# A change to a kernel

A Trainium2 kernel in Tile for eight cores. Each change is traced through the code before it is run; then its result is given, and at the end why.

## The inputs

From the reference program:

~~~python
D_MODEL = 2048
BATCH = 1
SEQ = 256
DEPTH = 2
HEAD_DIM = 128
D_ATT = D_MODEL // 2
N_HEADS_ATT = D_ATT // HEAD_DIM
Q_BLOCK = 128
D_SC = D_MODEL // 4
N_GROUPS_SC = 4
SC_WIDTH = 3
D_CF = D_MODEL // 4
N_GROUPS_CF = 4
CF_WIDTH = 31
N_BRANCH = 3
D_FF = 4 * D_MODEL
N_IN = 3 * D_ATT + 3 * D_SC + 2 * D_CF + N_BRANCH * D_MODEL
RMS_EPS = 1e-6
LN_EPS = 1e-5
kernel_name = 'gated_parallel_hybrid_sb_conv_block'
_drawn_inputs = setup_float32
def setup_float32(seed: int = 0) -> dict:
    key = jax.random.key(0)
    ks = jax.random.split(key, 20)
    f32 = jnp.float32
    def nrm(k, shape, fan_in):
        return jax.random.normal(k, shape, f32) * (fan_in ** -0.5)
    def gain(k, shape):
        return jnp.ones(shape, f32) + 0.02 * jax.random.normal(k, shape, f32)
    return {
        'x': jax.random.normal(ks[0], (BATCH, SEQ, D_MODEL), f32),
        'ln_mix_pre': gain(ks[1], (DEPTH, D_MODEL)),
        'ln_mix_post': gain(ks[2], (DEPTH, D_MODEL)),
        'ln_mlp_pre': gain(ks[3], (DEPTH, D_MODEL)),
        'ln_mlp_post': gain(ks[4], (DEPTH, D_MODEL)),
        'w_in': nrm(ks[5], (DEPTH, D_MODEL, N_IN), D_MODEL),
        'conv_a_w': nrm(ks[6], (DEPTH, SC_WIDTH, D_SC), SC_WIDTH),
        'proj_a': nrm(ks[7], (DEPTH, D_SC, D_MODEL), D_SC),
        'proj_b': nrm(ks[8], (DEPTH, D_ATT, D_MODEL), D_ATT),
        'conv_c_w': nrm(ks[9], (DEPTH, CF_WIDTH, D_CF), CF_WIDTH),
        'conv_c_b': 0.02 * jax.random.normal(ks[10], (DEPTH, D_CF), f32),
        'norm_c_g': gain(ks[11], (DEPTH, D_CF)),
        'norm_c_b': 0.02 * jax.random.normal(ks[12], (DEPTH, D_CF), f32),
        'proj_c': nrm(ks[13], (DEPTH, D_CF, D_MODEL), D_CF),
        'w_o': nrm(ks[14], (DEPTH, D_MODEL, D_MODEL), D_MODEL),
        'w_up': nrm(ks[15], (DEPTH, D_MODEL, D_FF), D_MODEL),
        'w_down': nrm(ks[16], (DEPTH, D_FF, D_MODEL), D_FF),
    }
def setup_float32(seed=0):
    import zlib
    import numpy as np
    out = dict(_drawn_inputs(seed))
    spreads = {}
    factors = {'ln_mix_post': 2.741,
     'ln_mlp_pre': 3.016,
     'ln_mlp_post': 9.884,
     'norm_c_g': 5.07,
     'norm_c_b': 5.972}
    for name, (base, spread) in spreads.items():
        noise = np.random.default_rng([zlib.crc32(name.encode()), seed]).standard_normal(out[name].shape)
        drawn = base * np.exp(spread * noise) if base else spread * noise
        out[name] = __import__('jax').numpy.asarray(drawn.astype(out[name].dtype))
    for name, factor in factors.items():
        out[name] = (out[name] * factor).astype(out[name].dtype)
    return out
def setup_inputs():
    return {k: jnp.asarray(v).astype(jnp.bfloat16) for k, v in setup_float32(0).items()}
~~~

## The kernel

This version passes the check below.

~~~python
import concourse.bass as bass
from concourse import mybir
BF = mybir.dt.bfloat16
F32 = mybir.dt.float32
ALU = mybir.AluOpType
ACT = mybir.ActivationFunctionType
C8 = ("core_a", "core_b", "hbm")
GROUPS = [list(range(8))]
DEPTH = 2
WINDOW = 2
FLIGHT_NS = 3500
MM = 0.064
RMS_EPS = 1e-6
LN_EPS = 1e-5
SCALE = 128 ** -0.5
def input_shard_spec():
    return {
        "proj_a": (None, None, C8),
        "proj_b": (None, None, C8),
        "proj_c": (None, None, C8),
        "w_o": (None, C8, None),
        "w_up": (None, None, C8),
        "w_down": (None, C8, None),
        "conv_a_w": (None, None, C8),
        "conv_c_w": (None, None, C8),
        "conv_c_b": (None, C8),
        "norm_c_g": (None, C8),
        "norm_c_b": (None, C8),
    }
class Order:
    def __init__(self):
        self.t, self.dma, self.at, self.todo, self.count = 0.0, 4.0, {}, [], 0
    def step(self, name, prio, deps, cost, *fns):
        for i, fn in enumerate(fns):
            this = name if i + 1 == len(fns) else f"{name}/{i}"
            self.todo.append((prio, self.count, this, deps, cost / len(fns), fn))
            self.count += 1
            deps = [(this, 0.0)]
        self.todo.sort(key=lambda s: s[:2])
    def load(self, name, cost):
        self.dma = max(self.dma, self.t) + cost
        self.at[name] = self.dma + 1.0
    def exchange(self, name, delay, cost=1.5):
        busy = self.dma > self.t + delay
        self.dma = max(self.dma, self.t + delay) + cost
        self.at[name] = self.t + delay + (2.0 if busy else 0.0) + cost + 1.8
    def run(self):
        while self.todo:
            best, best_at = None, None
            for s in self.todo:
                if any(d not in self.at for d, _ in s[3]):
                    continue
                at = max([self.at[d] + lag for d, lag in s[3]] + [0.0])
                if at <= self.t:
                    best, best_at = s, self.t
                    break
                if best is None or at < best_at:
                    best, best_at = s, at
            self.todo.remove(best)
            self.t = max(self.t, best_at) + best[4]
            self.at[best[2]] = self.t
            best[5]()
class Kernel:
    def __init__(self, tc, ins, outs, pools):
        self.tc, self.nc, self.ins, self.out = tc, tc.nc, ins, outs[0]
        self.const, self.wp, self.wk, self.psb, self.psg, self.pss = pools
        self.hist = []
        self.od = Order()
        self.w = {}
        self.pid = self.nc.sync.partition_id()
    def wload(self, out, in_):
        inst = self.nc.sync.dma_start(out=out, in_=in_)
        if len(self.hist) >= WINDOW:
            self.tc.add_manual_dep(
                inst.ins,
                self.hist[-WINDOW].ins.name,
                mybir.DependencyInfo(mybir.DependencyClass.Sync, mybir.DependencyReason.DATA),
                reason="bound the loads in flight",
            )
        self.hist.append(inst)
    def load_x(self):
        nc = self.nc
        self.xs = []
        self.xf = [self.const.tile([128, 256], F32, name=f"xf{h}") for h in range(2)]
        for h in range(2):
            xb = self.const.tile([128, 256], BF, name=f"xb{h}")
            nc.sync.dma_start(
                out=xb[:],
                in_=self.ins["x"][0, bass.ds(self.pid * 16 + h * 128, 16), :].rearrange(
                    "t (q c) -> (t q) c", q=8
                ),
            )
            self.xs.append(xb)
    def load_gains(self, names, l, eng=None):
        for n in names:
            t = self.const.tile([128, 256], BF, name=f"{n}{l}")
            src = self.ins[n][l, :].rearrange("(q c) -> q c", q=8).partition_broadcast(16)
            (eng or self.nc.sync).dma_start(out=t[:], in_=src)
            self.gain[n, l] = t[:]
    def constants(self):
        nc, const = self.nc, self.const
        g = nc.gpsimd
        self.eps = const.tile([128, 2], F32, name="eps")
        g.memset(self.eps[:, 0:1], RMS_EPS)
        g.memset(self.eps[:, 1:2], LN_EPS)
        self.ident = const.tile([128, 128], BF, name="ident")
        g.memset(self.ident[:], 0.0)
        g.affine_select(out=self.ident[:], in_=self.ident[:], compare_op=ALU.not_equal, fill=1.0,
                        base=0, pattern=[[-1, 128]], channel_multiplier=1)
        self.blk = const.tile([128, 128], F32, name="blk")
        g.memset(self.blk[:], 1.0 / 2048)
        b3 = self.blk[:].rearrange("p (a b) -> p a b", b=8)
        g.affine_select(out=b3, in_=b3, compare_op=ALU.is_ge, fill=0.0, base=0,
                        pattern=[[-8, 16], [0, 8]], channel_multiplier=1)
        g.affine_select(out=b3, in_=b3, compare_op=ALU.is_ge, fill=0.0, base=7,
                        pattern=[[8, 16], [0, 8]], channel_multiplier=-1)
        self.ones = const.tile([128, 128], BF, name="ones")
        g.memset(self.ones[:], 1.0)
        self.sum1 = const.tile([128, 16], F32, name="sum1")
        g.memset(self.sum1[:], 1.0)
        self.avg = const.tile([128, 128], F32, name="avg")
        g.memset(self.avg[:], 1.0 / (512 * 16))
        self.tri = const.tile([128, 128], BF, name="tri")
        g.affine_select(out=self.tri[:], in_=self.ones[:], compare_op=ALU.is_gt, fill=0.0, base=0,
                        pattern=[[-1, 128]], channel_multiplier=1)
        self.msk = const.tile([128, 128], BF, name="msk")
        g.affine_select(out=self.msk[:], in_=self.ones[:], compare_op=ALU.is_gt, fill=0.0, base=0,
                        pattern=[[1, 128]], channel_multiplier=-1)
        id2 = const.tile([128, 64], BF, name="id2")
        g.memset(id2[:], 0.0)
        for base in (0, -64):
            g.affine_select(out=id2[:], in_=id2[:], compare_op=ALU.not_equal, fill=1.0,
                            base=base, pattern=[[-1, 64]], channel_multiplier=1)
        self.id2 = id2
    def load_chan(self):
        st = self.const.tile([74, 2, 64], BF, name="stg")
        lo = 0
        for n in ("conv_c_w", "conv_a_w"):
            rows = DEPTH * self.ins[n].shape[1]
            src = self.ins[n].rearrange("l k c -> (l k) c")
            self.nc.sync.dma_start(out=st[lo:lo + rows], in_=src.unsqueeze(1).broadcast_to([rows, 2, 64]))
            lo += rows
        for n in ("conv_c_b", "norm_c_g", "norm_c_b"):
            src = self.ins[n][:, :].unsqueeze(1).broadcast_to([DEPTH, 2, 64])
            self.nc.sync.dma_start(out=st[lo:lo + DEPTH], in_=src)
            lo += DEPTH
        self.stg = st
    def conv_setup(self):
        nc, const = self.nc, self.const
        pt = self.pss.tile([128, 74], BF, name="pt_c", tag="s")
        nc.tensor.transpose(pt[:], self.stg[:].rearrange("p h c -> p (h c)"), self.ident[0:74, 0:74])
        sc = const.tile([128, 74], F32, name="sc")
        nc.vector.tensor_copy(sc[:], pt[:])
        neg = const.tile([128, 4], F32, name="neg")
        nc.vector.tensor_scalar(out=neg[:], in0=sc[:, 70:74], scalar1=-1.0, scalar2=None, op0=ALU.mult)
        out = []
        for l in range(DEPTH):
            c0 = 31 * l
            wpair = const.tile([128, 16], BF, name=f"wpair{l}")
            nc.vector.memset(wpair[:], 0.0)
            nc.vector.tensor_copy(wpair[64:128, :], sc[64:128, c0:c0 + 31:2])
            nc.vector.tensor_copy(wpair[0:64, 0:15], sc[0:64, c0 + 1:c0 + 31:2])
            diag = const.tile([128, 16, 128], BF, name=f"diag{l}")
            nc.gpsimd.memset(diag[:, :, 0:64], 0.0)
            nc.vector.tensor_tensor(
                out=diag[:, :, 64:128],
                in0=self.id2[:].unsqueeze(1).broadcast_to([128, 16, 64]),
                in1=wpair[:].unsqueeze(2).broadcast_to([128, 16, 64]),
                op=ALU.mult,
            )
            ubuf = const.tile([128, 288], BF, name=f"ubuf{l}")
            nc.gpsimd.memset(ubuf[:], 0.0)
            pbuf = const.tile([64, 258], F32, name=f"pbuf{l}")
            nc.gpsimd.memset(pbuf[:], 0.0)
            col = lambda i: sc[:, i:i + 1]
            out.append(dict(
                diag=diag, ubuf=ubuf, pbuf=pbuf,
                kT=const.tile([128, 2, 128], BF, name=f"kT{l}"),
                vt=const.tile([128, 2, 128], BF, name=f"vt{l}"),
                aw=[col(62 + 3 * l + i) for i in range(3)], cb=col(68 + l), g=col(70 + l), b=col(72 + l),
                ng=neg[:, l:l + 1], nb=neg[:, 2 + l:3 + l],
            ))
        return out
    def tile_load(self, l, name, shape, parts):
        t = self.wp.tile(shape, BF, name=f"w_{name}", tag=f"w_{name}")
        cost = 0.0
        for at, src, us in parts:
            self.wload(t[at], src)
            cost += us
        self.w[l, name] = t
        self.od.load(f"w{l}{name}", cost)
    def load_s(self, l, name):
        w = self.ins["w_in"]
        cols = {"s2": (3584, 5120), "s1": (3072, 4608), "s3": (4096,)}[name]
        parts = []
        for i, lo in enumerate(cols):
            src = w[l, :, bass.ds(self.pid * 64 + lo, 64)].rearrange("(k p) c -> p k c", p=128)
            parts.append(((slice(None), slice(None), slice(64 * i, 64 * i + 64)), src, 1.5))
        self.tile_load(l, name, [128, 16, 64 * len(cols)], parts)
    def load_qkv(self, l, name):
        lo = 1024 * "qkv".index(name)
        src = self.ins["w_in"][l, :, bass.ds(self.pid * 128 + lo, 128)].rearrange("(k p) c -> p k c", p=128)
        self.tile_load(l, name, [128, 16, 128], [((slice(None),), src, 2.9)])
    def load_gate(self, l, b):
        w = self.ins["w_in"]
        for kh in range(2):
            src = w[l, 1024 * kh:1024 * kh + 1024, bass.ds(self.pid * 256 + 5632 + 2048 * b, 256)]
            self.tile_load(l, f"g{b}{kh}", [128, 8, 256], [((slice(None),), src.rearrange("(k p) c -> p k c", p=128), 1.6)])
    def load_proj(self, l):
        ins = self.ins
        self.tile_load(l, "pb", [128, 8, 256], [((slice(None),), ins["proj_b"][l].rearrange("(r p) c -> p r c", p=128), 1.6)])
        self.tile_load(l, "ac", [128, 8, 256], [
            ((slice(0, 64),), ins["proj_a"][l].rearrange("(r p) c -> p r c", p=64), 0.8),
            ((slice(64, 128),), ins["proj_c"][l].rearrange("(r p) c -> p r c", p=64), 0.8),
        ])
    def load_wo(self, l):
        for m in range(2):
            self.tile_load(l, f"o{m}", [128, 2048], [((slice(None),), self.ins["w_o"][l, 128 * m:128 * m + 128, :], 1.6)])
    def load_up(self, l, c):
        for kh in range(2):
            src = self.ins["w_up"][l, 1024 * kh:1024 * kh + 1024, 256 * c:256 * c + 256]
            self.tile_load(l, f"u{c}{kh}", [128, 8, 256], [((slice(None),), src.rearrange("(k p) c -> p k c", p=128), 1.6)])
    def load_dn(self, l, m):
        self.tile_load(l, f"d{m}", [128, 2048], [((slice(None),), self.ins["w_down"][l, 128 * m:128 * m + 128, :], 1.6)])
    def allgather(self, dst, src, stream):
        with self.tc.collective(replica_groups=GROUPS, shared_outs=[dst[:]], sems=1, stream=stream) as cc:
            inc = cc.remote_dma_broadcast_einops(dst[:], src[:], remote_sem=cc.sems[0], repeat="R p f -> S p R f")
            cc.wait_inc(cc.sems[0], inc, acquire=[dst[:]], expected_ns=FLIGHT_NS)
    def square_sum(self, x):
        junk = self.wk.tile([128, 256], F32, name="junk")
        ss = self.wk.tile([128, 1], F32, name="ss")
        self.nc.scalar.activation(out=junk[:], in_=x[:], func=ACT.Square, accum_out=ss[:])
        return ss
    def rstd(self, ss):
        nc = self.nc
        st = self.pss.tile([128, 1], F32, name="st", tag="s")
        nc.tensor.matmul(st[:], lhsT=self.blk[:], rhs=ss[:], start=True, stop=True)
        rs = self.wk.tile([128, 1], F32, name="rs")
        nc.scalar.activation(out=rs[:], in_=st[:], func=ACT.Ln, bias=self.eps[:, 0:1])
        nc.scalar.activation(out=rs[:], in_=rs[:], func=ACT.Exp, scale=-0.5)
        return rs
    def prenorm(self, key, h, gain, deps):
        nc, od = self.nc, self.od
        x = self.xs[h]
        xg = self.wk.tile([128, 256], F32, name="xg")
        ss = self.square_sum(x)
        nc.vector.tensor_tensor(out=xg[:], in0=x[:], in1=gain, op=ALU.mult)
        hn = self.wk.tile([128, 256], BF, name="hn")
        def norm():
            rs = self.rstd(ss)
            nc.vector.tensor_scalar(out=hn[:], in0=xg[:], scalar1=rs[:], scalar2=None, op0=ALU.mult)
        def turn():
            pt = self.pss.tile([128, 2, 128], BF, name="pt", tag="s")
            for j in range(2):
                nc.tensor.transpose(pt[:, j, :], hn[:, 128 * j:128 * j + 128], self.ident[:])
            hs = self.wk.tile([128, 256], BF, name="hs")
            nc.vector.tensor_copy(
                hs[:].rearrange("p (j q t) -> p j q t", j=2, q=8),
                pt[:].rearrange("p j (t q) -> p j q t", q=8),
            )
            hT = self.wk.tile([128, 8, 256], BF, name=f"hT{h}")
            self.allgather(hT, hs, f"h{h}")
            self.hT[key] = hT
            od.exchange(f"{key}", 0.5)
        od.step(f"{key}n", 0, deps, 0.1, norm)
        od.step(f"{key}t", 0, [(f"{key}n", 1.25)], 0.2, turn)
    def reduce_norm(self, key, h, src, gain, then, delay):
        nc, od = self.nc, self.od
        got = self.wk.tile([128, 8, 256], BF, name=f"got{h}", tag=f"ex{h}")
        with self.tc.collective(replica_groups=GROUPS, shared_outs=[got[:]], sems=1, stream=f"r{h}") as cc:
            inc = cc.remote_dma_broadcast_einops(
                got[:], src[:].rearrange("p (q c) -> p q c", q=8), remote_sem=cc.sems[0],
                rearrange="R (S t) q c -> S (t q) R c")
            cc.wait_inc(cc.sems[0], inc, acquire=[got[:]], expected_ns=FLIGHT_NS)
        od.exchange(f"{key}g", delay)
        state = {}
        def total():
            ps = self.psg.tile([128, 256], F32, name="ps_r", tag="g")
            for r in range(8):
                nc.tensor.matmul(ps[:], lhsT=self.ident[:], rhs=got[:, r, :], start=r == 0, stop=r == 7)
            state["ss"] = self.square_sum(ps)
            state["og"] = og = self.wk.tile([128, 256], F32, name="og")
            nc.vector.tensor_tensor(out=og[:], in0=ps[:], in1=gain, op=ALU.mult)
        def norm():
            rs = self.rstd(state["ss"])
            xn = self.wk.tile([128, 256], BF, name=f"xl{h}") if then is None else self.xf[h]
            nc.vector.scalar_tensor_tensor(out=xn[:], in0=state["og"][:], scalar=rs[:], in1=self.xs[h][:], op0=ALU.mult, op1=ALU.add)
            self.xs[h] = xn
            if then is None:
                self.store(h)
            else:
                self.prenorm(then[0], h, then[1], [(f"{key}p", 1.85)])
        if then is None:
            od.step(f"{key}w", 99 + 100 * DEPTH, [(f"{key}s", 0.0)], 0.0, lambda: self.keep_warm(36))
        od.at[f"{key}s"] = od.t
        od.step(f"{key}r", 0, [(f"{key}g", 0.0)], 1.0, total)
        od.step(f"{key}p", 0, [(f"{key}r", 0.85)], 0.1, norm)
    @staticmethod
    def ktile(hT, k):
        q, j = k // 2, k % 2
        return hT[:, :, j * 128 + q * 16:j * 128 + q * 16 + 16]
    def postnorm(self, h, ps, gain, last=False):
        nc = self.nc
        og = self.wk.tile([128, 256], F32, name="og")
        nc.vector.tensor_tensor(out=og[:], in0=ps[:], in1=gain, op=ALU.mult)
        rs = self.rstd(ps)
        xn = self.wk.tile([128, 256], BF, name=f"xl{h}") if last else self.xf[h]
        nc.vector.scalar_tensor_tensor(out=xn[:], in0=og[:], scalar=rs[:], in1=self.xs[h][:], op0=ALU.mult, op1=ALU.add)
        self.xs[h] = xn
    def sigmoid_of_neg(self, e):
        self.nc.scalar.activation(out=e, in_=e, func=ACT.Ln, bias=1.0)
        self.nc.scalar.activation(out=e, in_=e, func=ACT.Exp, scale=-1.0)
    def keep_warm(self, n):
        ps = self.pss.tile([128, 128], F32, name="ps_w", tag="s")
        for _ in range(n):
            self.nc.tensor.matmul(ps[:], lhsT=self.ident[:], rhs=self.ident[:], start=True, stop=True)
    def feat(self, l, name, hk, then, m=128):
        S = {}
        def half(kh):
            def fn():
                if kh == 0:
                    S["ps"] = self.psb.tile([128, 128], F32, name=f"ps_{name}", tag="b")
                for k in range(8 * kh, 8 * kh + 8):
                    self.nc.tensor.matmul(S["ps"][0:m], lhsT=self.w[l, name][:, k, :], rhs=self.ktile(self.hT[hk], k),
                                          start=k == 0, stop=k == 15)
                if kh:
                    then(S["ps"])
            return fn
        return half(0), half(1)
    def wide(self, l, w, hk, name, then):
        S = {}
        def part(m, kh):
            def fn():
                if (m, kh) == (0, 0):
                    S["ps"] = self.psg.tile([128, 2, 128], F32, name=name, tag="g")
                for k in range(8):
                    self.nc.tensor.matmul(S["ps"][:, m, :], lhsT=self.w[l, f"{w}{kh}"][:, k, 128 * m:128 * m + 128],
                                          rhs=self.ktile(self.hT[hk], 8 * kh + k), start=(kh, k) == (0, 0), stop=(kh, k) == (1, 7))
                if (m, kh) == (1, 1):
                    then(S["ps"])
            return fn
        return [part(m, kh) for m in range(2) for kh in range(2)]
    def mixer_in(self, l, h):
        nc, wk, od, L = self.nc, self.wk, self.od, self.chan[l]
        K = f"{l}{h}"
        hk = f"H{l}{h}"
        P = slice(64, 128)
        p0, u0, n = 128 * h, 30 + 128 * h, h + 1
        mul = lambda out, a, b: nc.vector.tensor_tensor(out=out, in0=a, in1=b, op=ALU.mult)
        S = {}
        new = lambda name, shape, dt=F32, **kw: S.setdefault(name, wk.tile(shape, dt, name=f"{name}{h}", **kw))
        def reload(name):
            if h == 1 and l + 1 < DEPTH:
                (self.load_s if name[0] == "s" else self.load_qkv)(l + 1, name)
        def s2(ps):
            sg, u3 = new("sg", [128, 128], tag="sg"), new("u3", [64, 128], tag="u3")
            nc.scalar.activation(out=sg[P], in_=ps[P], func=ACT.Exp, scale=-1.0)
            self.sigmoid_of_neg(sg[P])
            nc.vector.tensor_copy(u3[:], ps[0:64])
            reload("s2")
        def s1(ps):
            S["s1"] = ps
            mul(L["ubuf"][P, u0:u0 + 128], ps[P], S["sg"][P])
            nc.vector.tensor_copy(L["ubuf"][0:64, u0 - 1:u0 + 127], L["ubuf"][P, u0:u0 + 128])
            reload("s1")
        def s3(ps):
            mul(L["pbuf"][:, p0 + 2:p0 + 130], ps[0:64], S["u3"][:])
            aw, c1 = L["aw"], new("c1", [64, 128], tag="c1")
            S["ysend"] = ysend = wk.tile([128, 256], BF, name=f"ysend{h}")
            nc.vector.tensor_scalar(out=c1[:], in0=L["pbuf"][:, p0 + 2:p0 + 130], scalar1=aw[2][0:64], scalar2=None, op0=ALU.mult)
            for i in (1, 0):
                nc.vector.scalar_tensor_tensor(out=c1[:], in0=L["pbuf"][:, p0 + i:p0 + i + 128], scalar=aw[i][0:64], in1=c1[:], op0=ALU.mult, op1=ALU.add)
            mul(ysend[0:64, 128:256], S["s1"][0:64], c1[:])
            reload("s3")
        def kk(ps):
            nc.scalar.copy(L["kT"][:, h, :], ps[:])
            reload("k")
        def conv():
            cps = self.pss.tile([128, 128], F32, name="cps", tag="s")
            for j in range(16):
                nc.tensor.matmul(cps[:], lhsT=L["diag"][:, j, :], rhs=L["ubuf"][:, p0 + 2 * j:p0 + 2 * j + 128], start=j == 0, stop=j == 15)
            uu = new("uu", [128, 2, 128])
            nc.scalar.activation(out=uu[P, 1, :], in_=cps[P], func=ACT.Square, bias=L["cb"][P])
            nc.vector.tensor_scalar(out=uu[P, 0, :], in0=cps[P], scalar1=L["cb"][P], scalar2=None, op0=ALU.add)
        def qq(ps):
            nc.scalar.activation(out=new("qT", [128, 128], BF, tag="qT")[:], in_=ps[:], func=ACT.Copy, scale=SCALE)
            reload("q")
        def stats():
            stp = self.pss.tile([16, 256], F32, name="stp", tag="s")
            nc.tensor.matmul(stp[:], lhsT=self.sum1[P], rhs=S["uu"][P].rearrange("p a t -> p (a t)"), start=True, stop=True)
            ssend = wk.tile([16, 256], F32, name="ssend")
            nc.vector.tensor_copy(ssend[:], stp[:])
            sall = new("sall", [128, 256])
            with self.tc.collective(replica_groups=GROUPS, shared_outs=[sall[:]], sems=1, stream=f"s{h}") as cc:
                inc = cc.remote_dma_broadcast_einops(sall[:], ssend[:], remote_sem=cc.sems[0], repeat="R p f -> S (R p) f")
                cc.wait_inc(cc.sems[0], inc, acquire=[sall[:]], expected_ns=FLIGHT_NS)
            od.exchange(f"{K}sall", 0.6, 0.4)
        def zz():
            S["z"] = zps = self.pss.tile([128, n, 128], F32, name="zps", tag="s")
            for i in range(n):
                nc.tensor.matmul(zps[:, i, :], lhsT=L["kT"][:, i, :], rhs=S["qT"][:], start=True, stop=True)
            az = new("az", [128, n, 128], tag="az")
            nc.scalar.activation(out=az[:], in_=zps[:], func=ACT.Abs)
            nc.scalar.activation(out=az[:], in_=az[:], func=ACT.Exp, scale=-1.0)
            nc.scalar.activation(out=az[:], in_=az[:], func=ACT.Ln, bias=1.0)
            sp = new("sp", [128, n, 128], BF, tag="sp")
            nc.vector.scalar_tensor_tensor(out=sp[:, h, :], in0=zps[:, h, :], scalar=0.0, in1=az[:, h, :], op0=ALU.max, op1=ALU.add)
            mul(sp[:, h, :], sp[:, h, :], self.msk[:])
            if h:
                nc.vector.scalar_tensor_tensor(out=sp[:, 0, :], in0=zps[:, 0, :], scalar=0.0, in1=az[:, 0, :], op0=ALU.max, op1=ALU.add)
            mz = new("mz", [128, n, 128], tag="mz")
            nc.vector.scalar_tensor_tensor(out=mz[:], in0=zps[:], scalar=0.0, in1=az[:], op0=ALU.min, op1=ALU.subtract)
        def vv(ps):
            nc.scalar.copy(new("vT", [128, 128], BF, tag="vT")[:], ps[:])
            reload("v")
        def vt():
            vtp = self.pss.tile([128, 128], BF, name="vtp", tag="s")
            nc.tensor.transpose(vtp[:], S["vT"][:], self.ident[:])
            nc.scalar.copy(L["vt"][:, h, :], vtp[:])
        def suffix():
            sp, mz = S["sp"], S["mz"]
            sps = self.pss.tile([128, n, 128], F32, name="sps", tag="s")
            for i in range(n):
                nc.tensor.matmul(sps[:, i, :], lhsT=self.tri[:], rhs=sp[:, i, :], start=True, stop=i == n - 1)
                if i < n - 1:
                    nc.tensor.matmul(sps[:, i, :], lhsT=self.ones[:], rhs=sp[:, n - 1, :], start=False, stop=True)
            nc.vector.tensor_tensor(out=mz[:], in0=mz[:], in1=sps[:], op=ALU.subtract)
            at = new("at", [128, n, 128], BF, tag="at")
            nc.scalar.activation(out=at[:], in_=mz[:], func=ACT.Exp)
            mul(at[:, h, :], at[:, h, :], self.msk[:])
        def attend():
            aps = self.pss.tile([128, 128], F32, name="aps", tag="s")
            for i in range(n):
                nc.tensor.matmul(aps[:], lhsT=L["vt"][:, i, :], rhs=S["at"][:, i, :], start=i == 0, stop=i == n - 1)
            nc.vector.tensor_copy(S["ysend"][:, 0:128], aps[:])
        def lnorm():
            uu, ysend = S["uu"], S["ysend"]
            mv = self.pss.tile([128, 2, 128], F32, name="mv", tag="s")
            nc.tensor.matmul(mv[:].rearrange("p a t -> p (a t)"), lhsT=self.avg[:], rhs=S["sall"][:], start=True, stop=True)
            m2 = new("m2", [128, 128])
            nc.scalar.activation(out=m2[P], in_=mv[P, 0, :], func=ACT.Square)
            nc.vector.tensor_tensor(out=uu[P, 0, :], in0=uu[P, 0, :], in1=mv[P, 0, :], op=ALU.subtract)
            nc.vector.tensor_tensor(out=m2[P], in0=mv[P, 1, :], in1=m2[P], op=ALU.subtract)
            nc.vector.tensor_scalar(out=m2[P], in0=m2[P], scalar1=0.0, scalar2=None, op0=ALU.max)
            nc.scalar.activation(out=m2[P], in_=m2[P], func=ACT.Ln, bias=self.eps[P, 1:2])
            nc.scalar.activation(out=m2[P], in_=m2[P], func=ACT.Exp, scale=-0.5)
            mul(uu[P, 0, :], uu[P, 0, :], m2[P])
            nc.scalar.activation(out=m2[P], in_=uu[P, 0, :], func=ACT.Exp, scale=L["ng"][P], bias=L["nb"][P])
            self.sigmoid_of_neg(m2[P])
            nc.vector.tensor_scalar(out=uu[P, 0, :], in0=uu[P, 0, :], scalar1=L["g"][P], scalar2=L["b"][P], op0=ALU.mult, op1=ALU.add)
            mul(ysend[P, 128:256], uu[P, 0, :], m2[P])
        def send():
            yg = wk.tile([128, 8, 256], BF, name=f"yg{h}", tag=f"ex{h}")
            self.allgather(yg, S["ysend"], f"y{h}")
            self.yg[l, h] = yg
            od.exchange(f"{K}yg", 0.0)
        base = 100 * l + 10 + 2 * h
        prev = None
        for name, fn in (("s2", s2), ("s1", s1), ("s3", s3), ("k", kk), ("q", qq), ("v", vv)):
            deps = [(hk, 0.0), ("chan", 0.5), (f"w{l}{name}", 0.0)] + ([(f"{K}{prev}", 0.0)] if prev else [])
            od.step(f"{K}{name}", base, deps, 16 * MM, *self.feat(l, name, hk, fn, 64 if name == "s3" else 128))
            prev = name
        cdep = [("chan", 0.0), (f"{K}s1", 1.0), (f"{K}s3", 0.0)] + ([(f"{l}0conv", 0.0)] if h else [])
        od.step(f"{K}conv", base - 1, cdep, 16 * MM, conv)
        od.step(f"{K}stats", base - 2, [(f"{K}conv", 0.8)], 0.6, stats)
        od.step(f"{K}z", base - 2, [(f"{K}q", 0.4)] + ([(f"{l}0z", 0.0)] if h else []), n * MM, zz)
        od.step(f"{K}vt", base - 2, [(f"{K}v", 0.4)], 0.1, vt)
        od.step(f"{K}sfx", base - 2, [(f"{K}z", 2.0 + 0.6 * h)], 2 * n * MM, suffix)
        od.step(f"{K}att", base - 2, [(f"{K}sfx", 1.3 + 0.3 * h), (f"{K}vt", 0.5)], n * MM, attend)
        od.step(f"{K}ln", base - 2, [(f"{K}sall", 0.0)], 0.6, lnorm)
        od.step(f"{K}send", base - 2, [(f"{K}ln", 4.2), (f"{K}att", 0.5)], 0.0, send)
        g = wk.tile([128, 3, 256], F32, name=f"g{h}")
        self.g[l, h] = g
        def gate(b):
            def fn(ps):
                nc.scalar.activation(out=g[:, b, :], in_=ps[:].rearrange("p m t -> p (m t)"), func=ACT.Exp, scale=-1.0)
                self.sigmoid_of_neg(g[:, b, :])
                if h == 1 and l + 1 < DEPTH:
                    self.load_gate(l + 1, b)
            return fn
        for b in range(3):
            deps = [(hk, 0.0), (f"w{l}g{b}0", 0.0), (f"w{l}g{b}1", 0.0)]
            if h:
                deps.append((f"{l}0gate{b}", 0.0))
            od.step(f"{K}gate{b}", base + 4, deps, 32 * MM, *self.wide(l, f"g{b}", hk, "ps_g", gate(b)))
    def mixer_out(self, l, h):
        nc, wk, od = self.nc, self.wk, self.od
        K = f"{l}{h}"
        S = {}
        fl = lambda t: t[:].rearrange("p m t -> p (m t)")
        mul = lambda out, a, b: nc.vector.tensor_tensor(out=out, in0=a, in1=b, op=ALU.mult)
        def ab(m):
            def fn():
                yg, pb = self.yg[l, h], self.w[l, "pb"]
                if m == 0:
                    S["yb"] = self.psb.tile([128, 2, 128], F32, name="yb", tag="b")
                for r in range(8):
                    nc.tensor.matmul(S["yb"][:, m, :], lhsT=pb[:, r, 128 * m:128 * m + 128], rhs=yg[:, r, 0:128], start=r == 0, stop=r == 7)
                if m:
                    S["t1"] = wk.tile([128, 256], F32, name="mx1")
                    mul(S["t1"][:], fl(S["yb"]), self.g[l, h][:, 1, :])
            return fn
        def ac(m):
            def fn():
                yg, w, ms = self.yg[l, h], self.w[l, "ac"], slice(128 * m, 128 * m + 128)
                if m == 0:
                    S["ya"], S["yc"] = (self.psb.tile([128, 2, 128], F32, name=n, tag="b") for n in ("ya", "yc"))
                ya, yc = S["ya"], S["yc"]
                for r in range(8):
                    nc.tensor.matmul(ya[:, m, :], lhsT=w[0:64, r, ms], rhs=yg[0:64, r, 128:256], start=r == 0, stop=r == 7)
                    nc.tensor.matmul(yc[:, m, :], lhsT=w[64:128, r, ms], rhs=yg[64:128, r, 128:256], start=r == 0, stop=r == 7)
                if m:
                    g, t1 = self.g[l, h], S["t1"]
                    t2 = wk.tile([128, 256], F32, name="mx2")
                    mul(t2[:], fl(ya), g[:, 0, :])
                    nc.vector.tensor_tensor(out=t1[:], in0=t1[:], in1=t2[:], op=ALU.add)
                    t3 = wk.tile([128, 256], F32, name="mx3")
                    mul(t3[:], fl(yc), g[:, 2, :])
                    S["mx"] = mx = wk.tile([128, 2, 128], BF, name="mx")
                    nc.vector.tensor_tensor(out=fl(mx), in0=t1[:], in1=t3[:], op=ALU.add)
                    if h == 1 and l + 1 < DEPTH:
                        self.load_proj(l + 1)
            return fn
        def wo(c):
            def fn():
                if c == 0:
                    S["osend"] = wk.tile([128, 2048], BF, name=f"osend{h}", tag=f"snd{h}")
                osend = S["osend"]
                ps = self.psb.tile([128, 512], F32, name="ps_o", tag="b")
                for m in range(2):
                    nc.tensor.matmul(ps[:], lhsT=S["mx"][:, m, :], rhs=self.w[l, f"o{m}"][:, 512 * c:512 * c + 512], start=m == 0, stop=m == 1)
                (nc.vector.tensor_copy if c % 2 else nc.scalar.copy)(osend[:, 512 * c:512 * c + 512], ps[:])
                if c == 3:
                    if h == 1 and l + 1 < DEPTH:
                        self.load_wo(l + 1)
                    self.reduce_norm(f"{K}O", h, osend, self.gain["ln_mix_post", l], (f"M{l}{h}", self.gain["ln_mlp_pre", l]), 0.9)
            return fn
        base = 100 * l + 5 + h
        deps = [(f"{K}yg", 0.0), (f"w{l}pb", 0.0), (f"w{l}ac", 0.0)] + [(f"{K}gate{b}", 0.0) for b in range(3)]
        if h:
            deps.append((f"{l}0proj", 0.0))
        od.step(f"{K}proj", base, deps, 32 * MM, ab(0), ab(1), ac(0), ac(1))
        deps = [(f"{K}proj", 1.8), (f"w{l}o0", 0.0), (f"w{l}o1", 0.0)] + ([(f"{l}0wo", 0.0)] if h else [])
        od.step(f"{K}wo", base, deps, 32 * MM, *[wo(c) for c in range(4)])
    def mlp(self, l, h):
        nc, wk, od = self.nc, self.wk, self.od
        K = f"{l}{h}"
        hk = f"M{l}{h}"
        S = {}
        def up(c):
            def fn(ps):
                if c == 0:
                    S["us"] = wk.tile([128, 8, 128], BF, name=f"us{h}")
                    S["fsend"] = wk.tile([128, 2048], BF, name=f"fsend{h}", tag=f"snd{h}")
                rl = wk.tile([128, 2, 128], F32, name="rl")
                nc.scalar.activation(out=rl[:], in_=ps[:], func=ACT.Relu)
                nc.vector.tensor_tensor(out=S["us"][:, 2 * c:2 * c + 2, :], in0=rl[:], in1=rl[:], op=ALU.mult)
                if h == 1 and l + 1 < DEPTH:
                    self.load_up(l + 1, c)
            return fn
        def down(p, m):
            def fn():
                if m == 0:
                    S[p] = [self.psb.tile([128, 512], F32, name="ps_f", tag="b") for _ in range(2)]
                for i in range(2):
                    c0 = 1024 * p + 512 * i
                    nc.tensor.matmul(S[p][i][:], lhsT=S["us"][:, m, :], rhs=self.w[l, f"d{m}"][:, c0:c0 + 512], start=m == 0, stop=m == 7)
                if m == 7:
                    for i in range(2):
                        c0 = 1024 * p + 512 * i
                        (nc.vector.tensor_copy if i else nc.scalar.copy)(S["fsend"][:, c0:c0 + 512], S[p][i][:])
                if p == 1 and h == 1 and l + 1 < DEPTH:
                    self.load_dn(l + 1, m)
                if (p, m) == (1, 7):
                    last = l + 1 == DEPTH
                    then = None if last else (f"H{l + 1}{h}", self.gain["ln_mix_pre", l + 1])
                    self.reduce_norm(f"{K}F", h, S["fsend"], self.gain["ln_mlp_post", l], then, 0.8)
            return fn
        base = 100 * l + 20 + 2 * h
        for c in range(4):
            deps = [(hk, 0.0), (f"w{l}u{c}0", 0.0), (f"w{l}u{c}1", 0.0)] + ([(f"{l}0up{c}", 0.0)] if h else [])
            od.step(f"{K}up{c}", base, deps, 32 * MM, *self.wide(l, f"u{c}", hk, "ps_u", up(c)))
        prev = f"{K}up3"
        lag = 0.7
        for p in range(2):
            for m in range(8):
                deps = [(prev, lag), (f"w{l}d{m}", 0.0)] + ([(f"{l}0dn{p}{m}", 0.0)] if h else [])
                lag = 0.0
                prev = f"{K}dn{p}{m}"
                od.step(prev, base + 1, deps, 8 * MM, down(p, m))
    def store(self, h):
        fin = self.wk.tile([128, 8, 256], BF, name=f"fin{h}", tag=f"ex{h}")
        self.allgather(fin, self.xs[h], f"h{h}")
        dst = self.out[0, 128 * h:128 * h + 128, :].rearrange("(r t) (q c) -> (t q) r c", r=8, q=8)
        self.nc.sync.dma_start(out=dst, in_=fin[:])
    def run(self):
        nc, od = self.nc, self.od
        nc.scalar.preload_act_table_set("natural_log_exp_and_others")
        self.gain = gain = {}
        self.hT, self.yg, self.g = {}, {}, {}
        self.load_x()
        self.load_gains(["ln_mix_pre"], 0, nc.scalar)
        self.constants()
        self.load_s(0, "s2")
        self.load_s(0, "s1")
        self.load_chan()
        self.load_s(0, "s3")
        for name in "kqv":
            self.load_qkv(0, name)
        for h in range(2):
            od.at[f"x{h}"] = 3.5 + h
            self.prenorm(f"H0{h}", h, gain["ln_mix_pre", 0], [(f"x{h}", 0.6)])
        for b in range(3):
            self.load_gate(0, b)
        self.load_gains(["ln_mix_post", "ln_mlp_pre"], 0)
        self.load_proj(0)
        self.load_wo(0)
        for c in range(4):
            self.load_up(0, c)
        self.load_gains(["ln_mlp_post"], 0)
        self.load_gains(["ln_mix_pre", "ln_mix_post", "ln_mlp_pre", "ln_mlp_post"], 1)
        for m in range(8):
            self.load_dn(0, m)
        self.chan = [{} for _ in range(DEPTH)]
        def chan():
            for mine, got in zip(self.chan, self.conv_setup()):
                mine.update(got)
        od.step("chan", 1, [("H01t", 0.5)], 0.1, chan)
        for l in range(DEPTH):
            for h in range(2):
                self.mixer_in(l, h)
            for h in range(2):
                self.mixer_out(l, h)
            for h in range(2):
                self.mlp(l, h)
        od.step("warm", 1, [("H01t", 0.0)], 0.0, lambda: self.keep_warm(36))
        od.run()
def kernel(tc, ins, outs):
    with (
        tc.sbuf_pool(name="const", bufs=1) as const,
        tc.sbuf_pool(name="wts", bufs=1) as wp,
        tc.sbuf_pool(name="work", bufs=1) as wk,
        tc.psum_pool(name="psb", bufs=3) as psb,
        tc.psum_pool(name="psg", bufs=2) as psg,
        tc.psum_pool(name="pss", bufs=3) as pss,
        tc.manual_schedule(engines={mybir.EngineType.PE}),
    ):
        Kernel(tc, ins, outs, (const, wp, wk, psb, psg, pss)).run()
~~~

## The check

Each version is built for the chip and then run in the instruction-level simulator with its race detector on. The run must end, and the outputs must be finite and agree with the reference within bounds. A version can fail by a data race, a semaphore race, a deadlock, NaN or inf, wrong values, a read of memory that it has not written, or a refusal by the build. The simulator fills memory that was never written with NaN and refuses most reads of bytes that still belong to an earlier tile. Tile gives a tile its slot at its first write; tiles of one tag take their slots in the order in which the code first writes them, while other ready work may be reordered; a deadlock over slots is found when the kernel is built. The race detector takes semaphore waits and drains, with what follows from them, as order. Queue order serves between TensorE's matmuls and transposes, except in the row-tile case below; on another engine it does not order a compute instruction's write after an earlier compute instruction's read, whatever the distance. It also counts as data races, when nothing orders them, two engines on one PSUM bank and 32-partition quadrant, reads included; two matmuls from different row tiles of one tiling mode into one bank and quadrant; and two Pool instructions in which different Q7 cores both read or both write the same 16 partitions, the cores being counted from each operand's start partition. A wait on an engine's compute instruction covers its earlier compute instructions. Most reads of SBUF or PSUM bytes last written under another tensor's name are refused, padding included.

## Change 1, to the kernel above

~~~diff
--- before.py
+++ after.py
@@ -7,9 +7,9 @@
 C8 = ("core_a", "core_b", "hbm")
 GROUPS = [list(range(8))]
 DEPTH = 2
-WINDOW = 2
+WINDOW = 3
 FLIGHT_NS = 3500
-MM = 0.064
+MM = 0.066
 RMS_EPS = 1e-6
 LN_EPS = 1e-5
 SCALE = 128 ** -0.5
@@ -182,21 +182,23 @@
             ))
         return out
     def tile_load(self, l, name, shape, parts):
-        t = self.wp.tile(shape, BF, name=f"w_{name}", tag=f"w_{name}")
-        cost = 0.0
+        if (l, name) not in self.w:
+            self.w[l, name] = self.wp.tile(shape, BF, name=f"w_{name}", tag=f"w_{name}")
+        t = self.w[l, name]
         for at, src, us in parts:
-            self.wload(t[at], src)
-            cost += us
-        self.w[l, name] = t
-        self.od.load(f"w{l}{name}", cost)
-    def load_s(self, l, name):
+            dst = t[at]
+            n = dst.shape[1] // 2
+            for i in range(2):
+                self.wload(dst[:, n * i:n * i + n], src[:, n * i:n * i + n])
+            self.od.load(f"w{l}{name}", us)
+    def load_s(self, l, name, which=slice(None)):
         w = self.ins["w_in"]
         cols = {"s2": (3584, 5120), "s1": (3072, 4608), "s3": (4096,)}[name]
         parts = []
         for i, lo in enumerate(cols):
             src = w[l, :, bass.ds(self.pid * 64 + lo, 64)].rearrange("(k p) c -> p k c", p=128)
             parts.append(((slice(None), slice(None), slice(64 * i, 64 * i + 64)), src, 1.5))
-        self.tile_load(l, name, [128, 16, 64 * len(cols)], parts)
+        self.tile_load(l, name, [128, 16, 64 * len(cols)], parts[which])
     def load_qkv(self, l, name):
         lo = 1024 * "qkv".index(name)
         src = self.ins["w_in"][l, :, bass.ds(self.pid * 128 + lo, 128)].rearrange("(k p) c -> p k c", p=128)
@@ -264,7 +266,7 @@
             od.exchange(f"{key}", 0.5)
         od.step(f"{key}n", 0, deps, 0.1, norm)
         od.step(f"{key}t", 0, [(f"{key}n", 1.25)], 0.2, turn)
-    def reduce_norm(self, key, h, src, gain, then, delay):
+    def reduce_norm(self, key, h, src, gain, then, delay, slack=False):
         nc, od = self.nc, self.od
         got = self.wk.tile([128, 8, 256], BF, name=f"got{h}", tag=f"ex{h}")
         with self.tc.collective(replica_groups=GROUPS, shared_outs=[got[:]], sems=1, stream=f"r{h}") as cc:
@@ -275,9 +277,16 @@
         od.exchange(f"{key}g", delay)
         state = {}
         def total():
-            ps = self.psg.tile([128, 256], F32, name="ps_r", tag="g")
-            for r in range(8):
-                nc.tensor.matmul(ps[:], lhsT=self.ident[:], rhs=got[:, r, :], start=r == 0, stop=r == 7)
+            if slack:
+                acc = self.wk.tile([128, 4, 256], F32, name=f"acc{h}", tag=f"snd{h}")
+                nc.vector.tensor_tensor(out=acc[:], in0=got[:, 0:4, :], in1=got[:, 4:8, :], op=ALU.add)
+                nc.vector.tensor_tensor(out=acc[:, 0:2, :], in0=acc[:, 0:2, :], in1=acc[:, 2:4, :], op=ALU.add)
+                nc.vector.tensor_tensor(out=acc[:, 0, :], in0=acc[:, 0, :], in1=acc[:, 1, :], op=ALU.add)
+                ps = acc[:, 0, :]
+            else:
+                ps = self.psg.tile([128, 256], F32, name="ps_r", tag="g")
+                for r in range(8):
+                    nc.tensor.matmul(ps[:], lhsT=self.ident[:], rhs=got[:, r, :], start=r == 0, stop=r == 7)
             state["ss"] = self.square_sum(ps)
             state["og"] = og = self.wk.tile([128, 256], F32, name="og")
             nc.vector.tensor_tensor(out=og[:], in0=ps[:], in1=gain, op=ALU.mult)
@@ -293,8 +302,8 @@
         if then is None:
             od.step(f"{key}w", 99 + 100 * DEPTH, [(f"{key}s", 0.0)], 0.0, lambda: self.keep_warm(36))
         od.at[f"{key}s"] = od.t
-        od.step(f"{key}r", 0, [(f"{key}g", 0.0)], 1.0, total)
-        od.step(f"{key}p", 0, [(f"{key}r", 0.85)], 0.1, norm)
+        od.step(f"{key}r", 0, [(f"{key}g", 0.0)], 0.0 if slack else 1.05, total)
+        od.step(f"{key}p", 0, [(f"{key}r", 3.2 if slack else 0.85)], 0.1, norm)
     @staticmethod
     def ktile(hT, k):
         q, j = k // 2, k % 2
@@ -359,18 +368,20 @@
             nc.vector.tensor_copy(u3[:], ps[0:64])
             reload("s2")
         def s1(ps):
-            S["s1"] = ps
+            S["s1"] = wk.tile([64, 128], F32, name=f"scb{h}", tag="scb")
+            nc.scalar.copy(S["s1"][:], ps[0:64])
+            S["ysend"] = wk.tile([128, 256], BF, name=f"ysend{h}")
             mul(L["ubuf"][P, u0:u0 + 128], ps[P], S["sg"][P])
             nc.vector.tensor_copy(L["ubuf"][0:64, u0 - 1:u0 + 127], L["ubuf"][P, u0:u0 + 128])
             reload("s1")
         def s3(ps):
             mul(L["pbuf"][:, p0 + 2:p0 + 130], ps[0:64], S["u3"][:])
             aw, c1 = L["aw"], new("c1", [64, 128], tag="c1")
-            S["ysend"] = ysend = wk.tile([128, 256], BF, name=f"ysend{h}")
+            ysend = S["ysend"]
             nc.vector.tensor_scalar(out=c1[:], in0=L["pbuf"][:, p0 + 2:p0 + 130], scalar1=aw[2][0:64], scalar2=None, op0=ALU.mult)
             for i in (1, 0):
                 nc.vector.scalar_tensor_tensor(out=c1[:], in0=L["pbuf"][:, p0 + i:p0 + i + 128], scalar=aw[i][0:64], in1=c1[:], op0=ALU.mult, op1=ALU.add)
-            mul(ysend[0:64, 128:256], S["s1"][0:64], c1[:])
+            mul(ysend[0:64, 128:256], S["s1"][:], c1[:])
             reload("s3")
         def kk(ps):
             nc.scalar.copy(L["kT"][:, h, :], ps[:])
@@ -456,11 +467,11 @@
             od.exchange(f"{K}yg", 0.0)
         base = 100 * l + 10 + 2 * h
         prev = None
-        for name, fn in (("s2", s2), ("s1", s1), ("s3", s3), ("k", kk), ("q", qq), ("v", vv)):
+        for name, fn in (("s2", s2), ("s1", s1), ("k", kk), ("q", qq), ("v", vv), ("s3", s3)):
             deps = [(hk, 0.0), ("chan", 0.5), (f"w{l}{name}", 0.0)] + ([(f"{K}{prev}", 0.0)] if prev else [])
             od.step(f"{K}{name}", base, deps, 16 * MM, *self.feat(l, name, hk, fn, 64 if name == "s3" else 128))
             prev = name
-        cdep = [("chan", 0.0), (f"{K}s1", 1.0), (f"{K}s3", 0.0)] + ([(f"{l}0conv", 0.0)] if h else [])
+        cdep = [("chan", 0.0), (f"{K}s1", 1.0)] + ([(f"{l}0conv", 0.0)] if h else [])
         od.step(f"{K}conv", base - 1, cdep, 16 * MM, conv)
         od.step(f"{K}stats", base - 2, [(f"{K}conv", 0.8)], 0.6, stats)
         od.step(f"{K}z", base - 2, [(f"{K}q", 0.4)] + ([(f"{l}0z", 0.0)] if h else []), n * MM, zz)
@@ -468,7 +479,7 @@
         od.step(f"{K}sfx", base - 2, [(f"{K}z", 2.0 + 0.6 * h)], 2 * n * MM, suffix)
         od.step(f"{K}att", base - 2, [(f"{K}sfx", 1.3 + 0.3 * h), (f"{K}vt", 0.5)], n * MM, attend)
         od.step(f"{K}ln", base - 2, [(f"{K}sall", 0.0)], 0.6, lnorm)
-        od.step(f"{K}send", base - 2, [(f"{K}ln", 4.2), (f"{K}att", 0.5)], 0.0, send)
+        od.step(f"{K}send", base - 2, [(f"{K}ln", 4.2), (f"{K}att", 0.5), (f"{K}s3", 1.6)], 0.0, send)
         g = wk.tile([128, 3, 256], F32, name=f"g{h}")
         self.g[l, h] = g
         def gate(b):
@@ -574,7 +585,7 @@
                 if (p, m) == (1, 7):
                     last = l + 1 == DEPTH
                     then = None if last else (f"H{l + 1}{h}", self.gain["ln_mix_pre", l + 1])
-                    self.reduce_norm(f"{K}F", h, S["fsend"], self.gain["ln_mlp_post", l], then, 0.8)
+                    self.reduce_norm(f"{K}F", h, S["fsend"], self.gain["ln_mlp_post", l], then, 0.9, slack=h == 0)
             return fn
         base = 100 * l + 20 + 2 * h
         for c in range(4):
@@ -595,18 +606,19 @@
         self.nc.sync.dma_start(out=dst, in_=fin[:])
     def run(self):
         nc, od = self.nc, self.od
-        nc.scalar.preload_act_table_set("natural_log_exp_and_others")
         self.gain = gain = {}
         self.hT, self.yg, self.g = {}, {}, {}
+        self.load_gains(["ln_mix_pre"], 0, nc.scalar)
+        self.load_s(0, "s2", slice(0, 1))
         self.load_x()
-        self.load_gains(["ln_mix_pre"], 0, nc.scalar)
+        nc.scalar.preload_act_table_set("natural_log_exp_and_others")
         self.constants()
-        self.load_s(0, "s2")
+        self.load_s(0, "s2", slice(1, 2))
         self.load_s(0, "s1")
         self.load_chan()
-        self.load_s(0, "s3")
         for name in "kqv":
             self.load_qkv(0, name)
+        self.load_s(0, "s3")
         for h in range(2):
             od.at[f"x{h}"] = 3.5 + h
             self.prenorm(f"H0{h}", h, gain["ln_mix_pre", 0], [(f"x{h}", 0.6)])
~~~

### Trace

1. Hunks in diff order.
 - `WINDOW = 3`, `MM = 0.066`: the number of loads in flight, and the per-matmul time that `Order` uses to choose PE order.
 - `tile_load`: takes the tile from `self.w` if present, splits each part in two on dim 1, and calls `od.load` per part.
 - `load_s`: gains `which`.
 - `reduce_norm`: with `slack`, a DVE add tree runs in `acc{h}` (tag `snd{h}`) instead of eight PE matmuls into tag `g`; step costs and lags change.
 - `s1`: copies `ps[0:64]` to `scb{h}` (tag `scb`, shared by both h) and creates `ysend`. `s3` reads that copy.
 - Feature order is now s2, s1, k, q, v, s3. `conv` drops its s3 dependency; `send` gains one.
 - `mlp`: delay 0.9, `slack=h == 0`.
 - `run`: loads reordered; s2 is loaded in two calls; s3 is loaded after q/k/v.

2. `tile_load` shapes. For s2, `t[at]` is [128, 16, 64], so n = 8 and k-tiles 0..7 and 8..15 are written, with `src` cut alike. For pb, [128, 8, 256] gives n = 4. For ac, [64, 8, 256] gives n = 4 on partitions 0..63 and then 64..127. For `o0`, [128, 2048] gives n = 1024. All halves cover their tile. In layer 0, s2 receives columns 0..63 in the first call and 64..127 in the second, into one tile, since `(0, "s2")` is then found. Layer 1 has its own key. Every byte is written before `feat` reads it.

3. `WINDOW`. `self.hist[-3]` is always an earlier load, so the manual edges point backwards only. They form no cycle among themselves.

4. Slack path. `acc` is 4·256·4 = 4096 bytes per partition; `fsend` is 2048·2 = 4096, so tag `snd0` does not grow. `acc`'s first write waits until `fsend0` has been sent, and that does not depend on `acc`. The adds read `got` blocks 0..3 and 4..7, then 0..1 with 2..3, then 0 with 1: all eight ranks are summed once. Both inputs share start partition 0, and the output is SBUF fp32. `ps` then feeds `square_sum` and `og` from SBUF, which is legal. The values hold.

5. `scb` and `ysend`. The ACT copy reads PSUM partitions 0..63 into SBUF fp32, and `mul` reads all 64 rows. `ysend` is created in `s1` and fully written by `s3`, `attend` and `lnorm`. `send` has dependencies on s3, ln and att, so those writes are traced before the gather. No unwritten byte is read.

6. Lifetimes under the new feature order. `u3` has `tag="u3"`, `scb` has `tag="scb"`, and `wk` has `bufs=1`, so each has one slot for both halves. `u3` of h=0 is written in s2 and last read in s3 (`mul(L["pbuf"]..., ps[0:64], S["u3"][:])`). `scb0` is last read in s3 as well. Question: can s2 or s1 of h=1 come on PE before s3 of h=0? PE is under `manual_schedule`, so `Order.run` decides and must be run by hand.

7. Load times. `dma` starts at 4.0 and each load adds its cost, with `at` = dma + 1.0. The two s2 parts give 7.0, at 8.0. s1 gives 10.0, at 11.0. k gives 12.9, at 13.9. q: 16.8. v: 19.7. s3: 20.2, at 21.2. All loads end near 61.8, so every early exchange counts as busy.

8. Opening. `H00n` runs at 4.1 to 4.2, `H01n` at 5.1 to 5.2, `H00t` at 5.45 to 5.65. H00 arrives at 5.65 + 0.5 + 2.0 + 1.5 + 1.8 = 11.45. `H01t` ends at 6.65, so H01 arrives at 12.45. `chan` ends at 7.25. Each feature half costs 8·0.066 = 0.528.

9. The h=0 steps have prio 10, those of h=1 prio 12, conv 9 and 11, stats/z/sfx of h=0 prio 8.
 - 11.45: s2 of h=0, to 12.51; s1 of h=0, to 13.56.
 - 13.56: k of h=0 waits for 13.9 and conv for 14.56. s2/0 of h=1 is ready since 12.45 and runs to 14.09.
 - k/0 of h=0 to 14.62, conv to 15.67, k of h=0 to 16.20.
 - q is due at 16.8 and stats at 16.47, so s2 of h=1 finishes, to 16.73.
 - stats to 17.33, q of h=0 to 18.39.
 - z is due at 18.79, so s1/0 of h=1 runs to 18.91; z to 18.98; s1 of h=1 to 19.51.
 - v is due at 19.7, conv of h=1 at 20.51, sfx at 20.98. k/0 of h=1 is ready and runs to 20.04.
 - v/0 of h=0 at 20.04, v to 21.09, sfx to 21.22, then s3 of h=0 (weights at 21.2).
 The answer to step 6 is that s2 and s1 of h=1 both precede s3 of h=0.

10. PSUM slots at that point. `feat` takes its tile from `psb`, tag "b", `bufs=3`, in the first half.
 - The s2 tile of h=1 is released only after `nc.vector.tensor_copy(u3[:], ps[0:64])`. That writes the second `u3`, whose slot is held until s3 of h=0 has read the first.
 - The s1 tile of h=1 is released only after `nc.scalar.copy(S["s1"][:], ps[0:64])`, which writes `scb1`. Its slot is held until s3 of h=0 has read `scb0`.
 - The k tile of h=1 has had only its first eight matmuls; its second half stands after v of h=0 in PE order.
 These are three tiles and three slots. The next PE instruction, v/0 of h=0, writes a fourth tile first.

11. Can any holder free itself? The k tile needs PE to pass v/0. The other two need the s3 matmuls of h=0, which also lie behind v/0 on PE. Reordering on DVE or ACT does not help, since the missing input is PE work. The earlier tiles (k and q of h=0) are already evacuated by ACT and their slots have been reused. The cycle v → slot → s3 → v is closed. It does not rest on how slots are picked, because all three are occupied.

12. The old order for comparison: the s3 weights came right after s1, at 12.5, so s3 of h=0 became ready at once after s1 and took precedence by prio. Only s2 of h=1 could have slipped in during a gap. The new late s3 load and the k, q, v chain open the interval.

13. Remaining places. `preload_act_table_set` still precedes the first activation in code. Dropping s3 from `cdep` is sound, as conv reads `ubuf` and `diag` only. With the 3.2 lag, `og` and `ss` of F00 stay live longer, but h=1 still has its up and down work (about 8.4 each) ahead, so the next total comes later.

14. Weighing: the arithmetic, shapes and first writes hold. The slot cycle over `psb`, `u3` and `scb` is fixed by the manual PE order in layer 0, on every schedule of the other engines. The forecast is a deadlock reported while the kernel is built.

Verdict before the run: it deadlocks (chance of passing: 7 in 100).

### Result

The version deadlocked.

~~~text
concourse.bass_interp.DeadlockException: Deadlock detected!
Tile got1_1253 (needed by I-1255, InstRemoteDMABroadcastHostgenTriggerAnt from kernel.py::272) is waiting for a slot of tag 'ex1' of pool 'work' (bufs=1); all of that tag's slots are held by yg1_981.
Tile got0_1046 (needed by I-1048, InstRemoteDMABroadcastHostgenTriggerAnt from kernel.py::272) is waiting for a slot of tag 'ex0' of pool 'work' (bufs=1); all of that tag's slots are held by yg0_751.
Tile hT0_1270 (needed by I-1271, InstRemoteDMABroadcastHostgenTriggerAnt from kernel.py::228) is waiting for a slot of tag 'hT0' (without tag= or offset=, a tile's tag is its name) of pool 'work' (bufs=1); all of that tag's slots are held by hT0_310.
Tile hT1_1386 (needed by I-1387, InstRemoteDMABroadcastHostgenTriggerAnt from kernel.py::228) is waiting for a slot of tag 'hT1' (without tag= or offset=, a tile's tag is its name) of pool 'work' (bufs=1); all of that tag's slots are held by hT1_321.
Tile u31_497 (needed by I-501, InstTensorCopy from kernel.py::368) is waiting for a slot of tag 'u3' of pool 'work' (bufs=1); all of that tag's slots are held by u30_414.
Tile scb1_564 (needed by I-565, InstTensorCopy from kernel.py::372) is waiting for a slot of tag 'scb' of pool 'work' (bufs=1); all of that tag's slots are held by scb0_436.
Tile ps_v_583 (needed by I-584, InstMatmult from kernel.py::333) is waiting for a slot of tag 'b' of pool 'psb' (bufs=3); all of that tag's slots are held by ps_k_574, ps_s1_536, ps_s2_441.
Tile w_k_681 (needed by I-682, InstDMACopy from kernel.py::72) is waiting for a slot of tag 'w_k' (without tag= or offset=, a tile's tag is its name) of pool 'wts' (bufs=1); all of that tag's slots are held by w_k_171.
If the tiles on a line above must be live at the same time, raise bufs= for their tag or give some of them another tag.
[cut]
~~~

## Trying a fix

Step 11 found it: u31_497 and scb1_564 wait for u30_414 and scb0_436, while ps_v_583 waits behind ps_k_574, ps_s1_536 and ps_s2_441. A slot per half for u3 and scb frees the s2 and s1 tiles and keeps the new order.

~~~diff
--- before.py
+++ after.py
@@ -363,5 +363,5 @@
                 (self.load_s if name[0] == "s" else self.load_qkv)(l + 1, name)
         def s2(ps):
-            sg, u3 = new("sg", [128, 128], tag="sg"), new("u3", [64, 128], tag="u3")
+            sg, u3 = new("sg", [128, 128], tag="sg"), new("u3", [64, 128])
             nc.scalar.activation(out=sg[P], in_=ps[P], func=ACT.Exp, scale=-1.0)
             self.sigmoid_of_neg(sg[P])
@@ -369,5 +369,5 @@
             reload("s2")
         def s1(ps):
-            S["s1"] = wk.tile([64, 128], F32, name=f"scb{h}", tag="scb")
+            S["s1"] = wk.tile([64, 128], F32, name=f"scb{h}")
             nc.scalar.copy(S["s1"][:], ps[0:64])
             S["ysend"] = wk.tile([128, 256], BF, name=f"ysend{h}")
~~~

With the name as tag, u31 and scb1 no longer wait for s3 of half 0, so two psb slots come free before v. The PE order is unchanged. The pools grow by 1024 bytes per partition to about 211,000 of about 212,800, recounted without padding. The sg, qT and vT readers of half 0 precede the next writers. The remaining risk is a later slot fault hidden behind this one, or tight padding. Chance of passing: 85 in 100.

The patched version passed the check.

The run confirms that the build no longer meets the slot cycle and that the pools fit; the patched version was not run on a chip. It does not show whether one of the two tags would have sufficed. The patch cures the fault, adds no order and gives up 1024 bytes per partition, no part of the change. No other place needs mending: `sg`, also one slot for both halves, is read in `s1` of half 0 before half 1 writes it.

## Why change 1 failed

The deciding rule is that, once all of a tag's slots are held, its next tile gets a slot only when one is released; it shows in the message, while the PE order comes from the code. The tag `u3` was shared before the change too, but there `s3` followed `s1` with its weights due at 12.5, so half 0 ran s2, s1 and s3 unbroken from 11.45 to about 14.52.

On a chip. The build stops while the instructions are being ordered, so no program exists and nothing reaches a chip.

The trace in hindsight. Steps 9 to 11 decided it, and they hold.

Step 12 is false where it says "Only s2 of h=1 could have slipped in during a gap". In the old order s2, s1 and s3 of half 0 run back to back at 1.024 each, so layer 0 has no gap there.

Step 13 is inexact where it says that conv reads `ubuf` and `diag` only: it also reads `L["cb"]`. That column comes from `chan`, on which conv still depends, so dropping s3 there remains sound, and the patched version passed with it dropped.

To carry over. When a change moves a step or its weight load later in a hand-ordered PE stream, run the order by hand and check whether the other half's PSUM tiles can be evacuated while single-slot work tiles still wait for the delayed step.
